# A change to a kernel

A Trainium2 kernel in raw Bass. Each change is traced through the code before it is run; then its result is given, and at the end why.

## The inputs

From the reference program:

~~~python
D_MODEL = 1024
BATCH = 1
SEQ = 256
DEPTH = 1
CHUNK = 64
N_MEM = 256
EPS = 1e-6
SB_HEADS = 8
SB_HEAD_DIM = 64
SB_WIDTH = SB_HEADS * SB_HEAD_DIM
SB_Q_BLOCK = 128
GDN_HEADS = 4
GDN_HEAD_DIM = 128
GDN_WIDTH = GDN_HEADS * GDN_HEAD_DIM
CONV_WIDTH = 4
X_HEADS = 4
X_HEAD_DIM = D_MODEL // X_HEADS
PEER_HEADS = 8
PEER_KEYS = 128
PEER_EXPERTS = PEER_KEYS * PEER_KEYS
PEER_TOPK = 16
PEER_QDIM = 256
PEER_TOKEN_BLOCK = 128
IN_SPLIT_SIZES = (SB_WIDTH, SB_WIDTH, SB_WIDTH, GDN_WIDTH, GDN_WIDTH, GDN_WIDTH, GDN_WIDTH,
                  GDN_HEADS, GDN_HEADS, D_MODEL, D_MODEL)
IN_COLS = 3 * SB_WIDTH + 4 * GDN_WIDTH + 2 * GDN_HEADS + 2 * D_MODEL
GLA_HEADS = 4
GLA_DK = 128
GLA_DV = 128
GLA_LOWRANK = 16
GLA_TAU = 16.0
GLA_QK = GLA_HEADS * GLA_DK
GLA_V = GLA_HEADS * GLA_DV
SGU_GROUPS = 4
SGU_GROUP_DIM = 128
SGU_BLOCK = 128
SGU_W = SGU_GROUPS * SGU_GROUP_DIM
PEER_DKEY = 256
PEER_NKEYS = 128
PEER_EXPERTS_2 = PEER_NKEYS * PEER_NKEYS
def setup_inputs(seed=0):
    out = dict(first_inputs(seed))
    for name, value in second_inputs(seed + 1).items():
        if name != "x":
            out[name + "_2"] = value
    return out
def setup_inputs(seed=0):
    import zlib
    import numpy as np
    out = dict(_drawn_inputs(seed))
    spreads = {}
    factors = {'g_cross': 3.327,
     'g_mem': 2.79,
     'gla_norm_g_2': 67.424,
     'sgu_ln_g_2': 154.462,
     'sgu_ln_b_2': 156.218,
     'sgu_b_2': 74.261,
     'g_peer': 3.065,
     'norm2_g_2': 21.175}
    for name, (base, spread) in spreads.items():
        noise = np.random.default_rng([zlib.crc32(name.encode()), seed]).standard_normal(out[name].shape)
        drawn = base * np.exp(spread * noise) if base else spread * noise
        out[name] = __import__('jax').numpy.asarray(drawn.astype(out[name].dtype))
    for name, factor in factors.items():
        out[name] = (out[name] * factor).astype(out[name].dtype)
    return out
~~~

## The kernel

This version passes the check below. Parts that the changes do not touch are left out, as marked.

~~~python
# ... lines 1 to 5 stand in the diff
ACT = mybir.ActivationFunctionType
AX = mybir.AxisListType
F32 = mybir.dt.float32
F32R = mybir.dt.float32r
I32 = mybir.dt.int32
U32 = mybir.dt.uint32
P = 128
S = 256
NT = S // P
D = 1024
KD = D // P
# ... lines 17 to 22 left out
SB_HEADS, SB_DIM = 8, 64
SB_W = SB_HEADS * SB_DIM
GH, GD = 4, 128
GW = GH * GD
TAPS = 4
XH, XD = 4, 256
NM = 256
PH, TOPK, NK = 8, 16, 128
LOWRANK = 16
GLA_TAU = 16.0
RAW, SPLIT, PARTS = 4, 2, 2
# ... lines 34 to 49 left out
LEVELS = [1, 2, 4, 8, 16, 32]
WEIGHT_SPACERS = (48, 16)
class Signal:
    def __init__(self, sem):
        self.sem, self.base, self.n = sem, 0, 0
    def up(self, by=1):
        self.n += by
        return by
    def at(self, k):
        return self.base + k
class Core:
    def __init__(self, nc, ctx):
        self.nc, self.ctx, self.signals, self.names = nc, ctx, {}, {}
# ... lines 63 to 66 left out
    def named(self, name):
        if name not in self.signals:
            self.signals[name] = Signal(self.ctx.enter_context(self.nc.semaphore(name)))
        return self.signals[name]
    def sb(self, name, shape, dt=F32, ctx=None, side=None):
        n = self.names[name] = self.names.get(name, 0) + 1
        name = name if n == 1 else f"{name}_{n}"
        return (ctx or self.ctx).enter_context(self.nc.sbuf_tensor(name, shape, dt, side=side))
# ... lines 75 to 81 left out
        self.XNT = tuple(self.sb(n, [P, KD, S], F32R, layer) for n in ("XNT_high", "XNT_low"))
# ... lines 83 to 92 left out
    def load_gains(self, sp, ahead=GAIN_SLOTS):
# ... lines 94 to 102 left out
    def add_units(self, w, c0, cols, width=UNIT_COLS):
        kt = w.shape[0] // P
        first = len(self.units)
# ... lines 106 to 116 left out
    def raw(self, m):
# ... lines 118 to 121 left out
    def load_unit(self, sp):
# ... lines 123 to 129 left out
        sp.dma_start(self.raw(m).rearrange("p (k n) -> p k n", k=kt), view).then_inc(sig.sem, 16)
# ... lines 131 to 154 left out
    def high(self, act, upto):
        while self.high_parts < upto:
# ... lines 157 to 161 left out
            self.nc.scalar.activation(self.part(self.w_hi, m, b), self.raw_part(m, b),
                                      ACT.Copy).then_inc(self.named("weights_high").sem, 1)
            self.high_parts += 1
    def low(self, v, upto):
        while self.low_parts < upto:
            m, b = divmod(self.low_parts, PARTS)
            v.wait_ge(self.named("weights_high").sem, self.low_parts + 1)
            self.nc.vector.tensor_tensor(self.part(self.w_lo, m, b), self.raw_part(m, b), self.part(self.w_hi, m, b).bitcast(F32),
                                         ALU.subtract).then_inc(self.named("weights_low").sem, 1)
            self.low_parts += 1
# ... lines 172 to 174 left out
class Filler:
    def __init__(self, K, src, units, dsts):
        self.K, self.src, self.units, self.dsts = K, src, units, dsts
        self.out = K.named("filled")
        self.out_base, self.chunk, self.evacuations = self.out.n, 0, 0
        done = K.named("projected")
        for u, m in enumerate(units):
            K.used_at[m] = done.n + u + 1
    def matmuls(self, pe, chunks):
        K = self.K
        ps, mm = K.ps, K.nc.tensor.matmul
        done = K.named("projected")
        for _n in range(min(chunks, CHUNKS * len(self.units) - self.chunk)):
            u, part = divmod(self.chunk, CHUNKS)
            m, (c, quarter) = self.units[u], divmod(part, CHUNKS // 2)
            hi, lo = K.split_weights(m)
            if part == 0 and u >= 2:
                pe.wait_ge(self.out.sem, self.out_base + u - 1)
            if c == 0 and quarter % 2 == 0:
                pe.wait_ge(K.named("weights_low").sem, PARTS * m + quarter // 2 + 1)
            for i in (2 * quarter, 2 * quarter + 1):
                for p, (w, x) in enumerate(((hi, self.src[0]), (hi, self.src[1]), (lo, self.src[0]))):
                    last = mm(ps[:, 6 + u % 2, c * S:(c + 1) * S], w[:, i, c * P:(c + 1) * P], x[:, i, :],
                              start=i == 0 and p == 0, stop=i == KD - 1 and p == 2)
            if part == CHUNKS - 1:
                last.then_inc(done.sem, done.up())
            self.chunk += 1
    def evacuate(self, act, op=ACT.Copy):
        u = self.evacuations
        act.wait_ge(self.K.named("projected").sem, self.K.used_at[self.units[u]])
        self.K.nc.scalar.activation(self.dsts[u], self.K.ps[:, 6 + u % 2, :].rearrange("p (c t) -> p c t", c=2),
                                    op).then_inc(self.out.sem, self.out.up())
        self.evacuations += 1
class SecondTile:
    def __init__(self, K, src, units, dst):
        self.K, self.src, self.units, self.dst = K, src, units, dst
        self.out, self.done = K.named("evacuated_vec"), K.named("projected")
        self.base, self.chunk, self.added = self.done.n, 0, 0
        for u, (m, _col) in enumerate(units):
            K.used_at[m] = self.base + u + 1
    def matmuls(self, pe, chunks):
        K = self.K
        for _n in range(min(chunks, KD * len(self.units) - self.chunk)):
            u, i = divmod(self.chunk, KD)
            m = self.units[u][0]
            hi, lo = K.split_weights(m)
            if i == 0 and u >= 2:
                pe.wait_ge(self.out.sem, self.out.at(u - 1))
            if i % (KD // PARTS) == 0:
                pe.wait_ge(K.named("weights_low").sem, PARTS * m + i // (KD // PARTS) + 1)
            for p, (w, x) in enumerate(((hi, self.src[0]), (hi, self.src[1]), (lo, self.src[0]))):
                last = K.nc.tensor.matmul(K.ps[:, 6 + u % 2, 0:UNIT_COLS], x[:, i, P:2 * P], w[:, i, :],
                                          start=i == 0 and p == 0, stop=i == KD - 1 and p == 2)
            if i == KD - 1:
                last.then_inc(self.done.sem, self.done.up())
            self.chunk += 1
    def add(self, v):
        u = self.added
        c = self.units[u][1]
        v.wait_ge(self.done.sem, self.base + u + 1)
# ... lines 235 to 237 left out
class Setup:
    def __init__(self, K, A):
        self.K, self.A = K, A
# ... lines 241 to 247 left out
    def keep(self, ap, pattern, base, channel, op=ALU.is_ge, fillv=0.0):
        self.K.nc.gpsimd.wait_ge(self.chk.sem, self.chk.n)
        self.K.nc.gpsimd.affine_select(out=ap, in_=ap, compare_op=op, fill=fillv, base=base, pattern=pattern,
                                       channel_multiplier=channel).then_inc(self.chk.sem, self.chk.up())
    def first(self):
        K, A, nc = self.K, self.A, self.K.nc
        with nc.Block() as block:
            @block.sync
            def _(sp):
                x_in = K.named("x_in")
                sp.dma_start(K.X[:, :, :], A["x"].rearrange("(t p) d -> p t d", p=P)).then_inc(x_in.sem, x_in.up(16))
# ... lines 259 to 270 left out
    def loads(self, sp):
        K, A = self.K, self.A
# ... lines 273 to 287 left out
        K, nc, ps = self.K, self.K.nc, self.K.ps
# ... lines 289 to 293 left out
    def copies(self, act):
        K, nc, ps = self.K, self.K.nc, self.K.ps
        act.wait_ge(self.params_ps.sem, self.params_ps.at(1))
        nc.scalar.activation(K.pcol[:, 0:K.NPROW], ps[:, 6, 0:K.NPROW], ACT.Copy).then_inc(self.params_out.sem, self.params_out.up())
        nc.scalar.activation(K.sgu_wT[:, :, :], ps[:, 7, :].rearrange("p (g i) -> p g i", g=4),
                             ACT.Copy).then_inc(self.params_out.sem, self.params_out.up())
    def exponent(self, act):
        K, sig = self.K, self.K.named("gate_exp")
        act.wait_ge(self.params_in.sem, 16 * 7)
        K.nc.scalar.activation(K.a_exp[:, :], K.a_log[:, :], ACT.Exp).then_inc(sig.sem, sig.up())
    def constants(self, pool):
        K, chk, fill, keep, g = self.K, self.chk, self.fill, self.keep, self.K.nc.gpsimd
# ... lines 306 to 329 left out
        g.iota(K.iota16i[:, :], [[1, TOPK]], base=0, channel_multiplier=0).then_inc(chk.sem, chk.up())
        pool.wait_ge(chk.sem, chk.n)
        g.tensor_copy(K.iota16[:, :], K.iota16i[:, :]).then_inc(chk.sem, chk.up())
        for b in range(2):
# ... lines 334 to 338 left out
            g.tensor_copy(K.level64[r, :, :], K.level[r, :, r]).then_inc(chk.sem, chk.up())
# ... lines 340 to 342 left out
def cols_jobs(K, units, src, dst, op, engine, arg=None, scale=1.0):
    out, c = [], 0
    for n in units:
        cols = K.units[n][2]
        for off in range(0, cols, UNIT_COLS):
            k = min(2, (cols - off) // P)
            d, a = dst, arg
            if len(dst.shape) == 3:
                d = dst[:, c:c + k, :]
                a = arg[:, c:c + k, :] if arg is not None else None
            out.append(("T", n, src, off, P, k, d, op, engine, a, scale))
            c += k
    return out
NORM_JOBS = [("N", None, None, 0, 0, 0, None, None, "V", None, 1.0)] * 2 * NT
def rows_jobs(K, units, src, dst, op, engine, scale=1.0, tiles=NT):
    out, c = [], 0
    for n in units:
        cols = K.units[n][2]
        out.append(("R", n, src, 0, cols, tiles, dst[:, 0:tiles, c:c + cols], op, engine, None, scale))
# ... lines 362 to 368 stand in the diff
        "projected", "evacuated_act", "evacuated_vec", "evacuation_step", "weights_low",
        "operand_high", "operand_low", "conv_padded", "conv_taps", "conv_silu", "gate_sigmoid"))
    sq_act, sq_vec, std, inv, normed, t_act = (K.named(n) for n in (
        "mean_square_act", "mean_square_vec", "std", "inv_std", "normed", "transposed_act"))
    small = ExitStack()
    if norm:
        n_src, n_rows, n_pair, n_at, n_waits, norm_arrived = norm
# ... lines 376 to 380 left out
    def evacuated(eng, upto):
        a = sum(1 for j in jobs[:upto] if j[8] == "A")
        if a:
            eng.wait_ge(e_act.sem, e_act.at(a))
        if upto - a > ahead:
            eng.wait_ge(e_vec.sem, e_vec.at(upto - a - ahead))
    def bank_of(j):
        return (j + (BANKS // 2 if ahead else 0)) % BANKS
# ... lines 389 to 393 left out
        return ps[:, bank_of(j), 0:k * m].rearrange("p (t c) -> p t c", t=k)
    first = [j for i, j in enumerate(units_of) if i == 0 or jobs[j][1] != jobs[units_of[i - 1]][1]]
    last_unit = jobs[-1][1]
    for j in units_of:
# ... lines 398 to 404 stand in the diff
                setup.loads(sp)
            K.load_gains(sp)
            if extra:
                extra(sp)
            if queries:
                wq, rows, ahead = queries
                K.query_slot = (last_unit - 1) % RAW
                for n, p in enumerate(ahead):
# ... lines 413 to 417 left out
            else:
                K.reload(sp, prefetch)
        @block.gpsimd
        def _(pool):
            if conv:
                nc.gpsimd.memset(conv[0][:, :, 0:TAPS - 1], 0.0).then_inc(padded.sem, padded.up())
            if setup:
                setup.constants(pool)
        @block.tensor
        def _(pe):
            for j, (kind, n, src, off, m, k, dst, op, e, arg, scale) in enumerate(jobs):
# ... lines 429 to 432 left out
                if setup and j == 6:
                    pe.wait_ge(setup.params_out.sem, setup.params_out.at(2))
# ... lines 435 to 443 left out
                if setup and j == n_waits:
                    setup.transposes(pe)
                    K.keep_busy(pe, 5, 8)
                if norm and j == n_waits:
# ... lines 448 to 473 left out
        def _(act):
            def operand(upto):
                for s in range(s_hi.n - s_hi.base, len(splits)):
# ... lines 477 to 481 left out
                    nc.scalar.activation(x_hi[:, :, :], src[:, :, :], ACT.Copy).then_inc(s_hi.sem, s_hi.up())
            if not setup:
                K.high(act, PARTS * jobs[units_of[0]][1] + (PARTS if units_of[0] == 0 or ahead else 1))
            if sigmoid is not None:
                nc.scalar.activation(sigmoid, sigmoid, ACT.Sigmoid).then_inc(gate.sem, gate.up())
            for j, (kind, n, src, off, m, k, dst, op, e, arg, scale) in enumerate(jobs):
# ... lines 488 to 499 left out
                if kind == "N":
                    T, half = divmod(n_jobs.index(j), 2)
                    act.wait_ge(done.sem, done.at(j + 1 - ahead))
                    nc.scalar.activation(n_pair[0][:, half * 4:half * 4 + 4, T * P:(T + 1) * P],
                                         ps[:, bank_of(j), :].rearrange("p (k t) -> p k t", k=4), ACT.Copy).then_inc(t_act.sem, t_act.up())
# ... lines 505 to 507 left out
                if setup and j == n_waits:
                    setup.copies(act)
                if e == "A":
                    act.wait_ge(done.sem, done.at(j + 1 - ahead))
                    nc.scalar.activation(dst, bank(j), op, scale=scale).then_inc(e_act.sem, e_act.up())
                operand(j + 1)
                if conv and j - 2 in conv[2]:
                    i = conv[2].index(j - 2)
                    act.wait_ge(taps.sem, taps.at(TAPS * 2 * (i + 1)))
                    c = conv[1][:, 2 * i:2 * i + 2, :]
                    nc.scalar.activation(c, c, ACT.Silu).then_inc(silu.sem, silu.up())
# ... lines 519 to 523 left out
        def _(v):
# ... lines 525 to 532 left out
            def convolve(c0):
                raw, cv = conv[0], conv[1]
                v.wait_ge(setup.params_out.sem, setup.params_out.at(1))
# ... lines 536 to 550 left out
            for j, (kind, n, src, off, m, k, dst, op, e, arg, scale) in enumerate(jobs):
                if norm and n_at and j == n_at[1]:
                    if both:
                        if norm_arrived:
                            v.wait_ge(norm_arrived.sem, 16)
                        for T in range(1, NT):
                            nc.vector.scalar_tensor_tensor(out=K.XN[:, T, :], in0=n_src[:, T, :], scalar=1.0 / D, in1=n_src[:, T, :],
# ... lines 558 to 566 left out
                if j < ahead:
                    continue
                if kind == "N":
                    i = n_jobs.index(j)
                    T, half = divmod(i, 2)
                    hi, lo = (x[:, half * 4:half * 4 + 4, T * P:(T + 1) * P] for x in n_pair)
                    v.wait_ge(t_act.sem, t_act.at(i + 1 - ahead))
# ... lines 574 to 580 stand in the diff
                    if op == "scale":
                        nc.vector.tensor_scalar(dst, bank(j), scale, None, ALU.mult).then_inc(e_vec.sem, e_vec.up())
                    elif op == "add":
                        nc.vector.tensor_tensor(dst, bank(j), dst, ALU.add).then_inc(e_vec.sem, e_vec.up())
                    elif op == "mul":
                        nc.vector.tensor_tensor(dst, bank(j), dst, ALU.mult).then_inc(e_vec.sem, e_vec.up())
                    else:
                        if sigmoid is not None:
                            v.wait_ge(gate.sem, gate.at(1))
                        nc.vector.tensor_tensor(arg, bank(j), arg, ALU.mult).then_inc(step.sem, step.up())
# ... lines 591 to 596 stand in the diff
    small.close()
# ... lines 598 to 604 stand in the diff
    NG = SB_HEADS // G
    A, R = G * S, G * (S + P)
# ... lines 607 to 613 stand in the diff
        def wide(g):
            return ps[:, 2 * g:2 * g + 2, :]
        def tail(g):
            return ps[:, 4 + g, :]
# ... lines 618 to 629 left out
        @block.sync
        def _(sp):
            K.reload(sp, fill.units[3] + 1)
        @block.tensor
        def _(pe):
            mm = nc.tensor.matmul
            def tail_scores(h):
                r = SB_DIM * (h % 2)
# ... lines 638 to 643 stand in the diff
                last.then_inc(z_even.sem, z_even.up())
                for h in range(g * G, (g + 1) * G):
                    r = SB_DIM * (h % 2)
                    b, c = wide_ps(h)
                    mm(ps[:, b, c:c + S], kT[r:r + SB_DIM, h // 2, 0:P], qT[r:r + SB_DIM, h // 2, :],
# ... lines 649 to 664 left out
            for g in range(NG):
                pe.wait_ge(masked.sem, masked.at(g + 1))
                for i in range(G // 2):
                    o = 2 * g + i
                    for n in range(2):
                        h, r = g * G + 2 * i + n, SB_DIM * n
                        x = wide_at(h)
                        mm(ps[r:r + SB_DIM, o, 0:S], v_rows[:, 0, h * SB_DIM:(h + 1) * SB_DIM], aw[:, g, x:x + S],
                           start=True, stop=True, skip_group_check=True)
                    for n in range(2):
                        h, r = g * G + 2 * i + n, SB_DIM * n
                        t = tail_at(h)
                        last = mm(ps[r:r + SB_DIM, o, P:S], v_rows[:, 1, h * SB_DIM:(h + 1) * SB_DIM], aw[:, g, t:t + P],
                                  start=False, stop=True, skip_group_check=True)
                last.then_inc(o_ps.sem, o_ps.up())
        @block.scalar
# ... lines 681 to 686 stand in the diff
                ac.activation(tail_of(lg, g), tail(g), ACT.Abs).then_inc(abs_out.sem, abs_out.up())
            for g in range(NG):
                act.wait_ge(abs_out.sem, abs_out.at(2 * (g + 1)))
                ac.activation(lg[:, g, :], lg[:, g, :], ACT.Exp, scale=-1.0).then_inc(a_step.sem, a_step.up())
# ... lines 691 to 702 left out
            for g in range(NG):
                act.wait_ge(o_ps.sem, o_ps.at(g + 1))
                ac.activation(o_pair[0][:, 2 * g:2 * g + 2, :], ps[:, 2 * g:2 * g + 2, 0:S], ACT.Copy).then_inc(o_out.sem, o_out.up())
# ... lines 706 to 711 stand in the diff
                v.wait_ge(a_step.sem, a_step.at(NG + g + 1))
                for z, l, t in ((wide(g), wide_of(lg, g), wide_of(sp_, g)), (tail(g), tail_of(lg, g), tail_of(sp_, g))):
                    ve.scalar_tensor_tensor(out=t, in0=z, scalar=0.0, in1=l, op0=ALU.max, op1=ALU.add).then_inc(sp_done.sem, sp_done.up())
            K.low(v, PARTS * (fill.units[2] + 1))
            K.low(v, PARTS * (fill.units[3] + 1))
            for g in range(NG):
                v.wait_ge(o_out.sem, o_out.at(g + 1))
                ve.tensor_tensor(o_pair[1][:, 2 * g:2 * g + 2, :], ps[:, 2 * g:2 * g + 2, 0:S],
                                 o_pair[0][:, 2 * g:2 * g + 2, :].bitcast(F32), ALU.subtract).then_inc(o_low.sem, o_low.up())
        @block.gpsimd
        def _(pool):
            def mask(t, g, sem, value, out):
                pool.wait_ge(sem, value)
                w = t[:, g, 0:A].rearrange("p (x s) -> p x s", s=S)[:, :, 0:P]
                for d in (w, t[:, g, A:R].rearrange("p (x s) -> p x s", s=P)):
# ... lines 727 to 743 stand in the diff
            return t[:, :, :, :].rearrange("p t h c -> p (t h) c")
        def half(b):
            return slice(b * CH, (b + 1) * CH)
        sq = K.XN.rearrange("p t (h s) -> p (t h) s", s=S)
        osq = K.XN.rearrange("p t (h s) -> p t h s", h=GH)[:, :, :, 0:P]
        kr, vr = sb("kr", [P, NT, GH, P]), sb("vr", [P, NT, GH, P])
        last = fill.units[-1]
# ... lines 751 to 755 left out
        X_, XT, ZT = (sb(n, [P, NT, GH, CH]) for n in ("X", "XT", "ZT"))
        Q_ = sb("Q", [P, len(LEVELS), NT, GH, CH])
        vb = sb("vb", [P, NT, GH, P])
        kbe, kd = (K.X[:, n, :].rearrange("p (t h c) -> p t h c", t=NT, h=GH) for n in range(2))
# ... lines 760 to 762 left out
        q_, k_, v_ = (cv[:, GH * n:GH * (n + 1), :] for n in range(3))
        egq, oT = k_, v_
        rows_ps, rows_out, squares, norm_ps, norm_inv, k_n, q_n = (sg(n) for n in (
            "rows_psum", "rows_out", "gd_squares", "gd_norm_psum", "inv_std", "normed", "gd_q_normalised"))
        dt_added, gate_exp, softplus, g_step, g_ready, beta_step, beta_rdy, gb_ready = (sg(n) for n in (
            "decay_logits", "gate_exp", "softplus", "gd_g_step", "gd_g", "gd_beta_step", "gd_beta", "gd_g_spread"))
# ... lines 769 to 778 left out
        o_sq, on_ps, on_ln, on_inv, o_gain, o_gated, o_high, o_low = (sg(n) for n in (
            "heads_squares", "heads_norm_psum", "gd_o_norm_ln", "heads_norm_inverse", "gd_o_gain", "gated_out", "operand_high", "operand_low"))
        gated, x_in, ba_ps = sg("gate_sigmoid"), sg("x_in"), sg("gd_gates_psum")
        ba = ps[:, 1, 64:64 + 2 * GH * NT].rearrange("p (t c) -> p t c", t=NT)
# ... lines 783 to 795 left out
        def _(sp):
# ... lines 797 to 799 left out
            sp.dma_start(K.X[:, :, :], x_rows).then_inc(x_in.sem, x_in.up(16))
            K.reload(sp, last + 1)
            sp.wait_ge(x_in.sem, x_in.at(16))
# ... lines 803 to 818 left out
        def _(v):
            ve = nc.vector
            v.wait_ge(ba_ps.sem, ba_ps.at(1))
# ... lines 822 to 917 left out
            for T in range(NT):
# ... lines 919 to 926 left out
                ve.tensor_tensor(o_pair[1][:, :, tt], o, o_pair[0][:, :, tt].bitcast(F32),
                                 ALU.subtract).then_inc(o_low.sem, o_low.up())
                K.low(v, PARTS * (last + 1) + 1)
        @block.scalar
        def _(act):
            ac = nc.scalar
            ac.activation(sq, cv[:, 0:2 * GH, :], ACT.Square).then_inc(squares.sem, squares.up())
            act.wait_ge(dt_added.sem, dt_added.at(1))
            ac.activation(eb, ba[:, :, 0:GH], ACT.Exp, scale=-1.0).then_inc(gate_exp.sem, gate_exp.up())
            ac.activation(absx, dtx, ACT.Abs).then_inc(gate_exp.sem, gate_exp.up())
            act.wait_ge(gate_exp.sem, gate_exp.at(2))
            ac.activation(expx, absx, ACT.Exp, scale=-1.0).then_inc(gate_exp.sem, gate_exp.up())
            act.wait_ge(gate_exp.sem, gate_exp.at(3))
            ac.activation(lnx, expx, ACT.Ln, bias=1.0).then_inc(softplus.sem, softplus.up())
            for T in range(NT):
                act.wait_ge(rows_ps.sem, rows_ps.at(T + 1))
                ac.activation(vr[:, T, :, :], bank4(4 + T), ACT.Copy).then_inc(rows_out.sem, rows_out.up())
# ... lines 944 to 949 left out
            ac.activation(sq, sq, ACT.Exp, scale=-0.5).then_inc(norm_inv.sem, norm_inv.up())
# ... lines 951 to 961 left out
            for T in range(NT):
                act.wait_ge(kt_ps.sem, kt_ps.at(T + 1))
                ac.activation(kr[:, T, :, :], bank4(4 + T), ACT.Copy).then_inc(kt_out.sem, kt_out.up())
# ... lines 965 to 969 left out
            for n in range(1, len(LEVELS)):
                for T in range(NT):
# ... lines 972 to 976 left out
                    ac.activation(ZT[:, T, :, :], half4(3 * T), ACT.Copy).then_inc(z_out.sem, z_out.up())
            for T in range(NT):
                act.wait_ge(sol_ps.sem, sol_ps.at(T + 1))
                ac.activation(u_[:, T, :, :], bank4(3 * T), ACT.Copy).then_inc(sol_out.sem, sol_out.up())
            act.wait_ge(w_ps.sem, w_ps.at(1))
            for b in (1, 0):
                ac.activation(wT[:, b, :, :, :], ps[:, 1 + 3 * b, :].rearrange("p (t h c) -> p t h c", t=NT, h=GH),
                              ACT.Copy).then_inc(w_out.sem, w_out.up())
            fill.evacuate(act)
            K.high(act, PARTS * (fill.units[6] + 1))
            for n in range(NCH):
                T, b = divmod(n, 2)
                act.wait_ge(o_ps.sem, o_ps.at(n + 1))
                ac.activation(oT[:, :, n * CH:(n + 1) * CH], half4(3 * (n % 2)), ACT.Copy).then_inc(o_out.sem, o_out.up())
# ... lines 991 to 993 left out
                if n == 1:
                    ac.activation(gate, gate, ACT.Sigmoid).then_inc(gated.sem, gated.up())
                    fill.evacuate(act)
                    K.high(act, PARTS * (fill.units[7] + 1))
                if n == NCH - 1:
                    act.wait_ge(o_gated.sem, o_gated.at(1))
                    ac.activation(o_pair[0][:, :, 0:P], oT[:, :, 0:P], ACT.Copy).then_inc(o_high.sem, o_high.up())
                    fill.evacuate(act)
                    K.high(act, PARTS * (last + 1) + 1)
                if n == 2 or n == NCH - 1:
                    t = n // 2 - (n == 2)
                    act.wait_ge(on_ps.sem, on_ps.at(t + 1))
                    ac.activation(osq[:, t, :, :], bank4(1 + 3 * t), ACT.Ln, scale=1.0 / GD,
                                  bias=K.eps[:, 0:1]).then_inc(on_ln.sem, on_ln.up())
                    act.wait_ge(on_ln.sem, on_ln.at(t + 1))
                    ac.activation(osq[:, t, :, :], osq[:, t, :, :], ACT.Exp, scale=-0.5).then_inc(on_inv.sem, on_inv.up())
# ... lines 1010 to 1012 left out
            ac.activation(o_pair[0][:, :, tt], oT[:, :, tt], ACT.Copy).then_inc(o_high.sem, o_high.up())
            fill.evacuate(act)
        @block.tensor
        def _(pe):
# ... lines 1017 to 1029 stand in the diff
                    fill.matmuls(pe, 1)
                    pe.wait_ge(rows_out.sem, rows_out.at(NT))
                last = mm(ps[:, 2 + c // 2, (c % 2) * S:(c % 2 + 1) * S], K.ones[:, :], sq[:, c, :], start=True, stop=True)
            last.then_inc(norm_ps.sem, norm_ps.up())
# ... lines 1034 to 1117 left out
            pe.wait_ge(z_out.sem, z_out.at(NT * (len(LEVELS) - 1)))
            pe.wait_ge(x_out.sem, x_out.at(NT * (len(LEVELS) - 1)))
            for T in range(NT):
                pe.wait_ge(xT_out.sem, xT_out.at(NT * (len(LEVELS) - 1) + T + 1))
# ... lines 1122 to 1176 left out
def stage_cross_attention(K, qT, kT, v_rows, o_pair, fill):
# ... lines 1178 to 1182 left out
    s_ps, mx, nmx, ex, den, w_rdy, wt_ps, wt_out, o_ps, o_out, o_low = (sg(n) for n in (
        "att_scores", "x_max", "x_neg_max", "softmax_exp", "softmax_inverse_sum", "att_weights", "transposed_psum", "transposed_vec",
        "heads_out_psum", "heads_out", "operand_low"))
    with ExitStack() as ctx, nc.Block() as block:
# ... lines 1187 to 1194 left out
        def _(pe):
# ... lines 1196 to 1214 left out
            def values(h):
                pe.wait_ge(wt_out.sem, wt_out.at(h + 1))
                if h >= 2:
                    pe.wait_ge(o_low.sem, o_low.at(h - 1))
# ... lines 1219 to 1234 left out
        def _(v):
            ve = nc.vector
            def maximum(h):
                v.wait_ge(s_ps.sem, s_ps.at(h + 1))
                ve.tensor_reduce(m_[:, h, :], ps[:, h % 2, :].rearrange("p (t m) -> p t m", m=NM), AX.X, ALU.max).then_inc(mx.sem, mx.up())
# ... lines 1240 to 1250 left out
            def low(h):
                v.wait_ge(o_out.sem, o_out.at(h + 1))
                ve.tensor_tensor(o_pair[1][:, 2 * h:2 * h + 2, :], ps[:, 4 + h % 2, :].rearrange("p (c s) -> p c s", s=S),
                                 o_pair[0][:, 2 * h:2 * h + 2, :].bitcast(F32), ALU.subtract).then_inc(o_low.sem, o_low.up())
# ... lines 1255 to 1274 left out
        def _(act):
# ... lines 1276 to 1292 left out
            for h in range(XH):
                act.wait_ge(o_ps.sem, o_ps.at(h + 1))
                nc.scalar.activation(o_pair[0][:, 2 * h:2 * h + 2, :], ps[:, 4 + h % 2, :].rearrange("p (c s) -> p c s", s=S),
                                     ACT.Copy).then_inc(o_out.sem, o_out.up())
    K.end_stage()
def stage_gla_sgu(K, qT, kr, vr, rT, alT, suT, sv, ya_pair, yb_pair, fill):
# ... lines 1299 to 1306 left out
    with ExitStack() as ctx, nc.Block() as block:
        def sb(name, shape, dt=F32):
            return K.sb("gl_" + name, shape, dt, ctx)
# ... lines 1310 to 1312 left out
        St = sb("S", [P, NCH, GH, P])
# ... lines 1314 to 1367 left out
        def _(v):
# ... lines 1369 to 1373 left out
            ve.tensor_reduce(mu[:, :], sv[:, :, :], AX.X, ALU.add).then_inc(vs.sem, vs.up())
# ... lines 1375 to 1430 left out
        def _(act):
# ... lines 1432 to 1443 left out
            ac.activation(dc[:, :, :, :], ps[:, 4, 0:16].rearrange("p (t h n) -> p t h n", t=NT, h=GH), ACT.Exp,
                          scale=1.0 / GLA_TAU).then_inc(kdec.sem, kdec.up())
# ... lines 1446 to 1461 left out
            ac.activation(sq[:, :, :], ps[:, 3:5, :].rearrange("p b (h s) -> p (b h) s", s=S), ACT.Ln,
                          scale=1.0 / GD, bias=K.eps[:, 0:1]).then_inc(on_sd.sem, on_sd.up())
# ... lines 1464 to 1472 left out
def stage_peer(K, rows, sk, nkeys, sk_dma, table_u, table_v, gelu, after, second, queries, out=None, unit=None):
# ... lines 1474 to 1492 left out
    with ExitStack() as ctx, nc.Block() as block:
        def sb(name, shape, dt=F32):
            return K.sb("ex_" + name, shape, dt, ctx)
# ... lines 1496 to 1508 left out
        qT = sb("query", [P, 2, 2, S])
# ... lines 1510 to 1516 left out
        gate, gsum, ginv = sb("gate", [P, 2, TOPK]), sb("gsum", [P, 2]), sb("ginv", [P, 2])
# ... lines 1518 to 1524 left out
        def square(act, T, k):
            q = after * T + k
            rows_in, rows_out = norm_of(T, k)
# ... lines 1528 to 1535 left out
        def scaled(v, T, k):
            q = after * T + k
            rows_in, rows_out = norm_of(T, k)
# ... lines 1539 to 1619 left out
        def _(v):
# ... lines 1621 to 1799 left out
            for n, j in enumerate(LAST_VEC):
# ... lines 1801 to 1810 left out
                ve.scalar_tensor_tensor(out=K.X[:, NT - 1, :], in0=value_slot(v_slot(j)), scalar=weight[:, g % 2, s:s + 1],
                                        in1=K.X[:, NT - 1, :], op0=ALU.mult, op1=ALU.add).then_inc(vec_used.sem, 1)
# ... lines 1813 to 1819 left out
        def _(act):
            def query(k):
# ... lines 1822 to 1825 left out
                nc.scalar.activation(qT[:, k % 2, :, t0 * P:t1 * P],
                                     ps[:, query_bank(k), :].rearrange("p (c t) -> p c t", c=2)[:, :, t0 * P:t1 * P],
                                     ACT.Copy).then_inc(q_out.sem, 1)
            def scored(k):
                p, t0, t1 = step(k)
                act.wait_ge(s_ps.sem, s_ps.at(k + 1))
                nc.scalar.activation(scores[:, t0:t1, 2 * p * NK:2 * (p + 1) * NK],
                                     ps[:, 2 + k % 2, :].rearrange("p (t c) -> p t c", t=NT)[:, t0:t1, :],
                                     ACT.Copy).then_inc(s_out.sem, 1)
# ... lines 1835 to 1839 left out
            def tokens_out(T):
                nc.scalar.activation(tokens(T), K.XN[:, T, :], ACT.Copy).then_inc(x_ps.sem, 1)
# ... lines 1842 to 1848 left out
            def keys(b):
                k = min(4, nkeys - 4 * b)
                act.wait_ge(sk_ps.sem, sk_ps.at(b + 1))
                nc.scalar.activation(sk[:, 4 * b:4 * b + k, :], ps[:, key_bank(b), 0:k * P].rearrange("p (k n) -> p k n", k=k),
                                     ACT.Copy).then_inc(sk_out.sem, sk_out.up())
            def columns(T):
                act.wait_ge(t_ps.sem, t_ps.at(2 * T + 1))
                nc.scalar.activation(xT[:, 0:4, T * P:(T + 1) * P], ps[:, 2 * NT + 2 * T, :].rearrange("p (k t) -> p k t", k=4),
                                     ACT.Copy).then_inc(t_act.sem, t_act.up())
# ... lines 1858 to 1879 left out
            for g in range(HEADS):
# ... lines 1881 to 1883 left out
                for s in range(TOPK):
# ... lines 1885 to 1896 left out
                    nc.scalar.activation(diag[:, n % DIAGS, :], K.ident[:, :], ACT.Copy,
                                         scale=weight[:, g % 2, s:s + 1]).then_inc(dia.sem, 1)
# ... lines 1899 to 1903 left out
            if unit:
                act.wait_ge(pe_used.sem, pe_used.at(on_tensor(more_tensor) + 1))
                act.wait_ge(vec_used.sem, vec_used.at(before_on_vector(more_vector) + 1))
                for half in range(2):
                    act.wait_ge(second.done.sem, second.base + len(second.units) + half + 1)
                    nc.scalar.activation(K.XNT[0][:, half * 4:half * 4 + 4, 0:P],
                                         ps[:, 2 * NT + half, :].rearrange("p (k t) -> p k t", k=4), ACT.Copy).then_inc(t_act.sem, t_act.up())
# ... lines 1911 to 1916 left out
        def _(pool):
# ... lines 1918 to 1947 left out
            pool.wait_ge(second.done.sem, second.base + len(second.units))
# ... lines 1949 to 2072 left out
    K.gains_used = first_gain + 1 + after
    K.end_stage()
def program(nc, A, out):
    with ExitStack() as root:
        K = Core(nc, root)
        sb = K.sb
        K.X = sb("X", [P, NT, D])
        K.XN = sb("XN", [P, NT, D])
        K.wring = sb("wring", [P, RAW, UNIT])
        K.gain = sb("gain", [P, GAIN_SLOTS, D])
        K.ident, K.ones, K.neg_ones, K.neg_tri, K.upper, K.lower, K.same = (
            sb(name, [P, P]) for name in ("ident", "ones", "neg_ones", "neg_tri", "upper", "lower", "same"))
        K.in_chunk = sb("in_chunk", [P, 2, P])
        K.id64, K.up64, K.low64 = (sb(name, [P, CH]) for name in ("id64", "up64", "low64"))
        K.level64 = sb("level64", [P, len(LEVELS), CH])
        K.eps, K.unread = sb("eps", [P, 1]), sb("unread", [P, 1])
        K.iota16i, K.iota16 = sb("iota16i", [P, TOPK], I32), sb("iota16", [P, TOPK])
        K.NPROW = TAPS * 3 * GH + 1 + GH
        K.prow, K.pcol = sb("prow", [64, P]), sb("pcol", [P, 64])
        K.gdn_gain = K.pcol[:, TAPS * 3 * GH:TAPS * 3 * GH + 1]
        K.gla_gain = K.pcol[:, TAPS * 3 * GH + 1:K.NPROW]
        K.wgu = sb("wgu", [LOWRANK, GW])
        K.a_log, K.a_exp, K.dt_bias = sb("a_log", [P, GH]), sb("a_exp", [P, GH]), sb("dt_bias", [P, GH])
        K.sgu_wT = sb("sgu_wT", [P, GH, P])
        K.gains = [A[n] for n in ("g_mix", "g_mem", "g_cross", "g_peer", "g_final", "norm1_g", "norm2_g", "final_g")]
# ... lines 2098 to 2100 left out
        add = K.add_units
        u_conv, u_sb, u_gz, u_ba = add(W1, 3 * SB_W, 3 * GW), add(W1, 0, 3 * SB_W), add(W1, 3 * SB_W + 3 * GW, GW), add(W1, 3 * SB_W + 4 * GW, P, P)
        u_gate1 = add(W1, gates1, 2 * D)
# ... lines 2104 to 2113 left out
        K.load_limit = u_k2[0]
        layer = K.open_layer()
        setup = Setup(K, A)
# ... lines 2117 to 2121 left out
        def merge(ups, out_units, pa, pb, gA, gB, queries=None, norm=None, extra=None):
            with ExitStack() as c:
                pm = K.XNT if queries else split_pair("merged", KD, c)
                jobs = cols_jobs(K, ups[0], pa, gA, "mul", "V")
                jobs += cols_jobs(K, ups[1], pb, gA, "mul_add", "V", arg=gB)
                n, pairs = len(jobs), KD // 2
                out = rows_jobs(K, out_units[0:RAW], pm, K.X, "add", "V", tiles=1 if queries else NT)
                if norm:
                    norm = norm[:3] + ((2, n + 1), None) + norm[3:]
                    out[2:2] = NORM_JOBS
                jobs += out
                splits = [(gA[:, 2 * j:2 * j + 2, :], pm[0][:, 2 * j:2 * j + 2, :], pm[1][:, 2 * j:2 * j + 2, :], pairs + j + 1)
                          for j in range(pairs)]
                stage_project(K, jobs, splits, {(n, 2 * j): j + 1 for j in range(pairs)}, norm_next=queries is not None,
                              sigmoid=gB, queries=queries, norm=norm, extra=extra)
        with ExitStack() as c:
            gates = sb("gates", [P, 2 * KD, S], ctx=c)
            gA, gB = gates[:, 0:KD, :], gates[:, KD:2 * KD, :]
            o_sb, o_g = split_pair("o_sb", GH, c), split_pair("o_g", GH, c)
            with ExitStack() as c2:
# ... lines 2142 to 2166 stand in the diff
            sk1 = sb("sk1", [P, 2 * PH, P], ctx=first_keys, side="right")
            mem = sb("mem", [P, NT, D], ctx=mem_rows, side="right")
            memT = tuple(sb(n, [P, KD, S], F32R, mem_pair, "right") for n in ("memT_high", "memT_low"))
# ... lines 2170 to 2174 left out
            merge(u_up1, u_mix, o_sb, o_g, gA, gB, norm=(mem, mem, memT, mem_in), extra=loads)
        with ExitStack() as c:
            c.enter_context(keys)
            c.enter_context(rows2)
            with ExitStack() as c2:
                qT, kT = sb("xa_q", [P, KD, S], ctx=c2), sb("xa_k", [P, KD, S], ctx=c2)
                vr = mem
                jobs = cols_jobs(K, u_ckv[0:4], memT, kT, ACT.Copy, "A")
                jobs += rows_jobs(K, u_ckv[4:8], memT, vr, "scale", "V")
                jobs[3:3] = NORM_JOBS
                stage_project(K, jobs, norm=(K.X, K.XN, K.XNT, (0, 0), None, None))
# ... lines 2186 to 2191 left out
                stage_project(K, rows_jobs(K, u_co[0:RAW], pair, K.X, "add", "V", tiles=1), norm_next=True,
                              queries=(A["w_pq"], value_rows, (4, 5, 6)))
# ... lines 2194 to 2200 left out
            with ExitStack() as c2:
# ... lines 2202 to 2206 left out
                gates = sb("gates2", [P, 2 * KD, S], ctx=c2)
                gA, gB = gates[:, 0:KD, :], gates[:, KD:2 * KD, :]
# ... lines 2209 to 2214 left out
                    jobs = rows_jobs(K, u_k2[0:1], K.XNT, k2, "scale", "V", tiles=1)
                    jobs += rows_jobs(K, u_k2[0:1], second_half, k2[:, 1:2, :], "scale", "V", tiles=1)
# ... lines 2217 to 2251 left out
    arrays, A = {}, {}
# ... lines 2253 to 2255 left out
        A[name if name in _KEEP or not name.endswith("_2") else name[:-2]] = ap
# ... lines 2257 to 2260 left out
~~~

## The check

Each version is built for the chip and then run in the instruction-level simulator with its race detector on. The run must end, and the outputs must be finite and agree with the reference within bounds. A version can fail by a data race, a semaphore race, a deadlock, NaN or inf, wrong values, a read of memory that it has not written, or a refusal by the build. The simulator fills memory that was never written with NaN and refuses most reads of bytes that still belong to an earlier tile.

## Change 1, to the kernel above

~~~diff
--- before.py
+++ after.py
@@ -1,5 +1,5 @@
 import itertools
-from contextlib import ExitStack
+from contextlib import ExitStack, nullcontext
 import concourse.bass as bass
 from concourse import mybir
 ALU = mybir.AluOpType
@@ -362,7 +362,7 @@
         c += cols
     return out
 def stage_project(K, jobs, splits=(), split_waits={}, conv=None, norm_next=False, sigmoid=None, queries=None,
-                  norm=None, extra=None, setup=None, ahead=0):
+                  norm=None, extra=None, setup=None, ahead=0, shared=None):
     nc = K.nc
     ps = K.ps
     done, e_act, e_vec, step, wlo, s_hi, s_lo, padded, taps, silu, gate = (K.named(n) for n in (
@@ -398,7 +398,7 @@
         K.used_at[jobs[j][1]] = done.n + j + 1 - ahead
     merged_at = min((j for j, _i in split_waits), default=0)
     prefetch = last_unit + 1 if queries else min(last_unit + 2, K.load_limit)
-    with nc.Block() as block:
+    with (nullcontext(shared) if shared else nc.Block()) as block:
         @block.sync
         def _(sp):
             if setup:
@@ -574,7 +574,8 @@
                     nc.vector.tensor_tensor(lo, ps[:, bank_of(j), :].rearrange("p (k t) -> p k t", k=4), hi.bitcast(F32),
                                             ALU.subtract).then_inc(e_vec.sem, e_vec.up())
                     continue
-                if j in first:
+                late = shared and j == len(jobs) - 1
+                if j in first and not late:
                     K.low(v, min(PARTS * (n + 2), PARTS * prefetch))
                 if e == "V":
                     v.wait_ge(done.sem, done.at(j + 1 - ahead))
@@ -591,6 +592,8 @@
                         v.wait_ge(step.sem, step.n)
                         v.wait_ge(e_vec.sem, e_vec.n)
                         nc.vector.tensor_tensor(dst, dst, arg, ALU.add).then_inc(e_vec.sem, e_vec.up())
+                if late:
+                    K.low(v, min(PARTS * (n + 2), PARTS * prefetch))
                 operand(j + (0 if j + 1 < merged_at else 1))
                 if conv and j in conv[2]:
                     convolve(2 * conv[2].index(j))
@@ -598,7 +601,7 @@
     if norm and n_at:
         K.gains_used += 1
     K.end_stage()
-def stage_stick_breaking(K, qT, kT, v_rows, o_pair, fill):
+def stage_stick_breaking(K, qT, kT, v_rows, o_pair, fill, block):
     nc = K.nc
     ps = K.ps
     G = 4
@@ -607,7 +610,9 @@
     z_ps, z_even, abs_out, sp_done, sp_masked, suffix, a_step, v_exp, masked, o_ps, o_out, o_low = (K.named(n) for n in (
         "att_scores", "sb_even_scores", "sb_abs", "softplus", "sb_softplus_masked", "suffix_psum", "log_step", "att_weights",
         "sb_weights_masked", "heads_out_psum", "heads_out", "operand_low"))
-    with ExitStack() as ctx, nc.Block() as block:
+    e_act, e_vec, constants = K.named("evacuated_act"), K.named("evacuated_vec"), K.named("pool_step")
+    copied = K.named("rows_out")
+    with ExitStack() as ctx:
         lg = K.sb("sb_log", [P, NG, R], ctx=ctx)
         sp_ = K.sb("sb_sp", [P, NG, R], ctx=ctx)
         aw = lg
@@ -638,6 +643,8 @@
                 b, c = tail_ps(h)
                 return mm(ps[:, b, c:c + P], kT[r:r + SB_DIM, h // 2, P:S], qT[r:r + SB_DIM, h // 2, P:S],
                           start=c == 0, stop=True, skip_group_check=True)
+            pe.wait_ge(e_act.sem, e_act.base)
+            pe.wait_ge(e_vec.sem, e_vec.base)
             for g in range(NG):
                 for h in range(g * G, (g + 1) * G, 2):
                     last = tail_scores(h)
@@ -681,6 +688,7 @@
         def _(act):
             ac = nc.scalar
             K.high(act, PARTS * (fill.units[1] + 1))
+            act.wait_ge(constants.sem, constants.base)
             for g in range(NG):
                 act.wait_ge(z_ps.sem, z_ps.at(g + 1))
                 ac.activation(wide_of(lg, g), wide(g), ACT.Abs).then_inc(abs_out.sem, abs_out.up())
@@ -706,6 +714,7 @@
         @block.vector
         def _(v):
             ve = nc.vector
+            v.wait_ge(constants.sem, constants.base)
             for g in range(NG):
                 if g == 0:
                     K.low(v, PARTS * (fill.units[1] + 1))
@@ -727,17 +736,18 @@
                     last = nc.gpsimd.affine_select(out=d, in_=d, compare_op=ALU.is_gt, fill=0.0, base=0,
                                                    pattern=[[0, G], [1, P]], channel_multiplier=-1)
                 last.then_inc(out.sem, out.up())
+            pool.wait_ge(copied.sem, copied.base)
             for g in range(NG):
                 mask(sp_, g, sp_done.sem, sp_done.at(2 * (g + 1)), sp_masked)
             for g in range(NG):
                 mask(aw, g, v_exp.sem, v_exp.at(2 * (g + 1)), masked)
     K.end_stage()
-def stage_delta_rule(K, cv, gzT, baT, o_pair, fill, gate, x_rows):
+def stage_delta_rule(K, cv, gzT, baT, o_pair, fill, gate, x_rows, block):
     nc = K.nc
     ps = K.ps
     sg = K.named
     NB = NT * GH
-    with ExitStack() as ctx, nc.Block() as block:
+    with ExitStack() as ctx:
         def sb(name, shape, dt=F32):
             return K.sb("gd_" + name, shape, dt, ctx)
         def pairs(t):
@@ -1017,13 +1027,15 @@
             mm = nc.tensor.matmul
             tr = nc.tensor.transpose
             for T in range(NT):
-                last = tr(ba[:, T, :], baT[:, T * P:(T + 1) * P], K.ident[0:2 * GH, 0:2 * GH])
-            last.then_inc(ba_ps.sem, ba_ps.up())
-            for T in range(NT):
                 for h in range(GH):
                     last = tr(ps[:, 4 + T, h * P:(h + 1) * P], v_[:, h, T * P:(T + 1) * P], K.ident[:, :])
                 last.then_inc(rows_ps.sem, rows_ps.up())
-            fill.matmuls(pe, 2)
+            fill.matmuls(pe, 1)
+            pe.wait_ge(o_low.sem, o_low.base)
+            for T in range(NT):
+                last = tr(ba[:, T, :], baT[:, T * P:(T + 1) * P], K.ident[0:2 * GH, 0:2 * GH])
+            last.then_inc(ba_ps.sem, ba_ps.up())
+            fill.matmuls(pe, 1)
             pe.wait_ge(squares.sem, squares.at(1))
             for c in range(2 * GH):
                 if c == GH:
@@ -2142,25 +2154,26 @@
                 gz = sb("gzT", [P, GH, S], ctx=c2)
                 ba = sb("baT", [2 * GH, S], ctx=c2)
                 cv = sb("cv", [P, 3 * GH, S], ctx=c2)
-                with ExitStack() as c3:
-                    sq_, sk_ = (K.XN[:, T, :].rearrange("p (c s) -> p c s", s=S) for T in range(NT))
-                    sv_ = sb("sb_v", [P, 4, S], ctx=c3)
-                    sv_r = sv_[:, :, :].rearrange("p a b -> p (a b)").rearrange("p (t n) -> p t n", t=NT)
-                    with ExitStack() as c4:
-                        raw = sb("raw", [P, 3 * GH, S + TAPS - 1], ctx=c4)
-                        K.sgu_raw, K.level = sb("sgu_raw", [P, GH, P], ctx=c4), sb("level", [P, len(LEVELS), P], ctx=c4)
-                        jobs = cols_jobs(K, u_conv, K.XNT, raw[:, :, TAPS - 1:], "scale", "V")
-                        parts = [2 * NT + j for j in (1, 3, 5, 7, 9, 11)]
-                        jobs += cols_jobs(K, u_sb[0:2], K.XNT, sq_, ACT.Copy, "A", scale=float(SB_DIM) ** -0.5)
-                        jobs += cols_jobs(K, u_sb[2:4], K.XNT, sk_, ACT.Copy, "A")
-                        jobs += rows_jobs(K, u_sb[4:6], K.XNT, sv_r, ACT.Copy, "A")
-                        jobs += cols_jobs(K, u_gz, K.XNT, gz, ACT.Silu, "A")
-                        jobs += cols_jobs(K, u_ba, K.XNT, ba[:, :], "scale", "V")
-                        stage_project(K, NORM_JOBS + jobs, conv=(raw, cv, parts), setup=setup,
-                                      norm=(K.X, K.XN, K.XNT, (0, 0), 2 * NT, K.named("x_in")))
-                    fill = Filler(K, K.XNT, u_gate1, [gates[:, 2 * u:2 * u + 2, :] for u in range(KD)])
-                    stage_stick_breaking(K, sq_, sk_, sv_r, o_sb, fill)
-                stage_delta_rule(K, cv, gz, ba, o_g, fill, gA, A["x"].rearrange("(t p) d -> p t d", p=P))
+                with nc.Block() as block:
+                    with ExitStack() as c3:
+                        sq_, sk_ = (K.XN[:, T, :].rearrange("p (c s) -> p c s", s=S) for T in range(NT))
+                        sv_ = sb("sb_v", [P, 4, S], ctx=c3)
+                        sv_r = sv_[:, :, :].rearrange("p a b -> p (a b)").rearrange("p (t n) -> p t n", t=NT)
+                        with ExitStack() as c4:
+                            raw = sb("raw", [P, 3 * GH, S + TAPS - 1], ctx=c4)
+                            K.sgu_raw, K.level = sb("sgu_raw", [P, GH, P], ctx=c4), sb("level", [P, len(LEVELS), P], ctx=c4)
+                            jobs = cols_jobs(K, u_conv, K.XNT, raw[:, :, TAPS - 1:], "scale", "V")
+                            parts = [2 * NT + j for j in (1, 3, 5, 7, 9, 11)]
+                            jobs += cols_jobs(K, u_sb[0:2], K.XNT, sq_, ACT.Copy, "A", scale=float(SB_DIM) ** -0.5)
+                            jobs += cols_jobs(K, u_sb[2:4], K.XNT, sk_, ACT.Copy, "A")
+                            jobs += rows_jobs(K, u_sb[4:6], K.XNT, sv_r, ACT.Copy, "A")
+                            jobs += cols_jobs(K, u_gz, K.XNT, gz, ACT.Silu, "A")
+                            jobs += cols_jobs(K, u_ba, K.XNT, ba[:, :], "scale", "V")
+                            stage_project(K, NORM_JOBS + jobs, conv=(raw, cv, parts), setup=setup,
+                                          norm=(K.X, K.XN, K.XNT, (0, 0), 2 * NT, K.named("x_in")), shared=block)
+                        fill = Filler(K, K.XNT, u_gate1, [gates[:, 2 * u:2 * u + 2, :] for u in range(KD)])
+                        stage_stick_breaking(K, sq_, sk_, sv_r, o_sb, fill, block)
+                    stage_delta_rule(K, cv, gz, ba, o_g, fill, gA, A["x"].rearrange("(t p) d -> p t d", p=P), block)
             sk_dma, mem_in, rows_dma = K.named("keys_in"), K.named("mem_in"), K.named("second_rows_in")
             keys, first_keys, mem_rows, mem_pair, rows1, rows2 = (ExitStack() for _n in range(6))
             sk2 = sb("sk2", [P, 2, P], ctx=keys, side="right")
~~~

### Trace

1. Hunks, in order.
 - The import gains `nullcontext`; `stage_project` gains `shared=None`.
 - The project stage enters the caller's block instead of its own, so its closing barrier goes.
 - In the vector stream, the last job's `K.low` moves behind its evacuation when `shared` is set.
 - Stick breaking takes `block` and names `e_act`, `e_vec`, `constants` and `copied`. PE waits on `e_act.base` and `e_vec.base`. ACT and vector wait on `constants.base`, Pool on `copied.base`.
 - The delta rule takes `block`. PE transposes v (banks 4, 5) first, runs one fill chunk, waits on `o_low.base`, then writes `ba` (bank 1) and runs one more chunk.
 - `program` wraps the three stages in one `nc.Block()`. SBUF scopes still close at the same points.

2. What does `.base` mean after the project stage? `at(k)` returns `self.base + k`, and stages begin counting at `at(1)`, so `K.end_stage()` must move `base` to `n`; its body is left out. All three stages still call it. `e_act.base` is then the count of all ACT evacuations and `e_vec.base` that of all vector ones. Both counts are incremented before the wait in each producer's stream, so the values are reachable. This reading needs each decorated body to be emitted at once; the printed lines do not show the block's internals.

3. The moved `K.low`. The last job is the single one of `u_ba` (128 columns), so it is also in `first`. Its own low weights were requested at the previous unit's first job: `PARTS * (n + 2)` there reaches past unit n+1, which is `u_ba`. PE therefore does not need the moved call to finish the last job. The vector engine waits on `done.at(j + 1)`, evacuates, then runs `low` for the next unit, waiting on `weights_high`. ACT's project stream does not depend on that low in any printed line. No cycle arises.

4. Project to stick breaking, PSUM. The project stage rotates over the banks, and stick breaking writes banks 0 to 5 for scores and 6, 7 for fill. First trip: `pe.wait_ge(e_act.sem, e_act.base)` and `pe.wait_ge(e_vec.sem, e_vec.base)` stand before `tail_scores(0)`. Every evacuation that reads a bank has then completed. The setup copies read banks 6 and 7 on ACT before later "A" evacuations; ACT is a strict FIFO and `setup.params_out.at(2)` was also awaited by PE at j == 6. Closed.

5. Project to stick breaking, SBUF. `lg` and `sp_` may land on `raw`, `sgu_raw`, `level` and the small statistics.
 - `raw` is read by the convolution on vector. ACT's last silu waited on `taps.at(TAPS * 2 * (i + 1))`, i = 5, thus 48, before ACT can write `lg`.
 - `sgu_raw` is read by the PE transposes, which precede `params_ps`, awaited in `copies`. The load into it precedes those transposes.
 - `level` is written and read by Pool in `constants`. Both first writers, ACT and vector, wait on `constants.base`. Whether `setup.chk` is that "pool_step" signal is in left-out lines. If it is, the last `level64` copies are counted.
 - `sp_` is written by vector only after `a_step`, which follows `z_ps`, which follows both PE waits.
 So the reused bytes have ordered owners.

6. Operands read early by stick breaking. `qT` and `kT` in XN and `sv_r` come from ACT jobs, covered by `e_act.base`. Pool-made triangles used for the suffix come after `sp_masked`, and that follows vector's wait on `constants.base`. Pool's mask reads `sp_` after `sp_done.at(2)` and `sp_done.at(4)`. Its extra wait on "rows_out" uses a base count; if setup's copies own it, they run long before. If nothing had incremented it, the base would be zero and pass at once. No hang.

7. Weights across the boundary. ACT starts with `K.high(act, PARTS * (fill.units[1] + 1))`, whose split slot was `u_ba`'s. Lines 157 to 161 are left out, but `used_at` is filled from `done` counts for every unit, and `Filler` continues the same numbering after the project stage. The wait's target is PE's last project job, which does not wait on stick breaking. That queue can move.

8. Stick breaking to delta rule, PSUM. Is bank 4 or 5 still being read when PE writes v's transposes? The tail scores there are read by ACT (Abs) and vector (`sp_done`). PE's value matmuls wait on `masked.at(g + 1)`, after both Pool masks and the exponent before them. PE reaches the delta rule after `masked.at(2)`. The hidden exponent inputs in 691 to 702 feed `v_exp`, awaited by Pool at `v_exp.at(4)`. The reads of banks 4 and 5 are over.
 Banks 0 to 3 hold the outputs: `o = 2 * g + i` gives 0, 1, 2, 3. ACT copies them, vector subtracts them, and the vector read increments `o_low` after waiting on `o_out`. The old order wrote bank 1 first; the new order waits on `o_low.base` before bank 1. The norm sums in banks 2 onward follow. That hazard is the one the reordering addresses.

9. Does the fill chunk moved before `ba_ps` create a cycle? In the delta rule ACT's first block is `dt_added.at(1)`, which needs `ba_ps`. A chunk that needed an evacuation made later in the delta rule would now stall PE ahead of `ba_ps`. The old code ran two chunks before the square sums and one at c == GH. The wait `self.out_base + u - 1` occurs only at part 0 of a unit, for u at least 2. How many chunks stick breaking issued and how many it evacuated is left out. Low weights up to `fill.units[3]` were requested in stick breaking. No printed line puts the chunk on an unmet boundary; this stays a small open risk.

10. Delta rule, SBUF. ACT's first instruction writes `sq` over XN, whose q and k PE read for scores. ACT has waited on `o_ps.at(2)`, and PE matmuls complete in program order, so those reads are done. It reads `cv`, written by ACT's own silu. Order inside ACT is not completion by itself, yet `z_ps` came after PE saw `e_act.base`, which counts evacuations younger than the silu. The chain holds.
 `vr` is written after `rows_ps`, behind all reads of `aw` and `sv_`. Vector starts with `ba_ps.at(1)`, also behind them, so `dtx` and the rest land on free bytes. PE reads `v_` and `baT` after the earlier `e_act` and `e_vec` waits. A Pool or SP instruction at the start of this stage would need its own wait; lines 783 to 818 are partly left out, and the X reload sits behind left-out lines 797 to 799.

11. Shared signals without a barrier. "softplus" is raised by vector in stick breaking and by ACT in the delta rule, but Pool's waits on it precede `masked`, hence `o_ps`, hence ACT. "rows_out" is next raised after `rows_ps`, and the setup waiters on PE and vector, and Pool's new wait, all precede that through `e_vec` and `masked`. Pool's new wait stands ahead of its masks. "gate_exp" rises after `dt_added`. "inv_std" and "normed" waits lie in the project stage, ahead of its evacuations. Each reuse is chained.

12. Weighing. Capacity is unchanged, since scopes nest as before, and every operand keeps its engine and memory. The riskiest new access is PE's write of `ba` into bank 1 while outputs of stick breaking are evacuated, closed by `pe.wait_ge(o_low.sem, o_low.base)`. The residual risk is a left-out Pool or DMA instruction, or the moved fill chunk. The forecast is a pass.

Verdict before the run: it passes the check (chance of passing: 76 in 100).

### Result

The version passed the check.

## Why change 1 passed

A near version failed with a data race:

~~~text
RaceCondition: Single-core race (core 0)
WRITE(sb_sp) without proper synchronization with prior op READ(level) which is Pool instruction #51, but this WRITE is only synchronized with Pool instructions through #10.
Prior Instruction I-215 :  PL TensorCopy wait:S[pool_step]>=43 out=[dt.float32@level64_set:[[384, 64], [1, 384]]] in=[dt.float32@level_set:[[768, 64], [128, 6], [1, 64]]]  update:S[pool_step]++1
[cut]
~~~

From that version to this one:

~~~diff
--- before.py
+++ after.py
@@ -611,5 +611,6 @@
         "att_scores", "sb_even_scores", "sb_abs", "softplus", "sb_softplus_masked", "suffix_psum", "log_step", "att_weights",
         "sb_weights_masked", "heads_out_psum", "heads_out", "operand_low"))
-    e_act, e_vec = K.named("evacuated_act"), K.named("evacuated_vec")
+    e_act, e_vec, constants = K.named("evacuated_act"), K.named("evacuated_vec"), K.named("pool_step")
+    copied = K.named("rows_out")
     with ExitStack() as ctx:
         lg = K.sb("sb_log", [P, NG, R], ctx=ctx)
@@ -688,4 +689,5 @@
             ac = nc.scalar
             K.high(act, PARTS * (fill.units[1] + 1))
+            act.wait_ge(constants.sem, constants.base)
             for g in range(NG):
                 act.wait_ge(z_ps.sem, z_ps.at(g + 1))
@@ -713,4 +715,5 @@
         def _(v):
             ve = nc.vector
+            v.wait_ge(constants.sem, constants.base)
             for g in range(NG):
                 if g == 0:
@@ -734,4 +737,5 @@
                                                    pattern=[[0, G], [1, P]], channel_multiplier=-1)
                 last.then_inc(out.sem, out.up())
+            pool.wait_ge(copied.sem, copied.base)
             for g in range(NG):
                 mask(sp_, g, sp_done.sem, sp_done.at(2 * (g + 1)), sp_masked)
~~~

The easiest place to break is the byte reuse after the project stage. With one block for three stages, no closing barrier separates `level`, which Pool is still reading in `g.tensor_copy(K.level64[r, :, :], K.level[r, :, r])`, from `sb_log` and `sb_sp`, which are allocated after that scope closes.

The near version had neither constants wait. Its message names a write of `sb_sp` against Pool instruction #51, the `TensorCopy` that reads `level` and updates `pool_step`, while the write was ordered only through Pool #10. The writer is likely the vector `scalar_tensor_tensor` with `out=t`, since the message does not name it.

`v.wait_ge(constants.sem, constants.base)` orders that write directly. `act.wait_ge(constants.sem, constants.base)` stands before the `lg` writes and also reaches vector through `a_step`. Which of the two would suffice alone was not run.

The rule comes from the code and the message: where no closing barrier separates the owners, SBUF bytes that change owner between compute instructions need a wait or an explicit drain covering the old owner's last access. The PSUM side is held by `e_act.base` and `e_vec.base` before the scores, and by `o_low.base` before `ba` in bank 1.

On a chip. No chip run of this version is shown, and a pass in the simulator leaves that open.

The trace in hindsight. Step 5 decided it. Its doubt whether `setup.chk` is "pool_step" is settled by the message, where the `level64` copy waits on and updates that semaphore.

Step 10 is false: "e_act.base, which counts evacuations younger than the silu". The project stage has 19 jobs, the last part is job 15, and its silu is issued at job 17, after that job's own `e_act` increment. Job 18 is a vector job, so no counted evacuation is younger. The order for `cv` comes instead from ACT's in-order queue and its later `a_step` increments, which reach PE through `sp_done` and Pool's later `masked`.

Steps 2, 7, 9 and 11 rested partly on left-out lines; the pass clears the fill chunk of step 9 in the simulator.

To carry over. When a block barrier between stages is removed, list each SBUF buffer whose scope closes there and find, for every first writer of the reused bytes, a wait covering the old owner's last access, Pool's setup work included. Check too whether a counted increment stands before or after the instruction it is said to cover.
